# A change to a kernel

A Trainium2 kernel in raw Bass. Each change is traced through the code before it is run; then its result is given, and at the end why.

## The inputs

From the reference program:

~~~python
D_MODEL = 1024
BATCH = 1
SEQ = 128
DEPTH = 2
DEC_BATCH = 1
DEC_SEQ = 512
PAST_LEN = 128
GRID_W = 64
N_BRANCH = 4
BRANCH_W = 256
CONV_W = 3
GQA_HEADS = 4
GQA_KV_HEADS = 2
GQA_GROUP = GQA_HEADS // GQA_KV_HEADS
GQA_HEAD_DIM = 64
RET_HEADS = 4
RET_KEY_DIM = 64
RET_VAL_DIM = 64
RET_CHUNK = 128
DIFF_HEADS = 4
DIFF_HEAD_DIM = 32
Q_BLOCK = 128
ROPE_THETA = 10000.0
EPS = 1e-6
GQA_Q_W = GQA_HEADS * GQA_HEAD_DIM
GQA_KV_W = GQA_KV_HEADS * GQA_HEAD_DIM
RET_QK_W = RET_HEADS * RET_KEY_DIM
RET_V_W = RET_HEADS * RET_VAL_DIM
DIFF_QK_W = DIFF_HEADS * 2 * DIFF_HEAD_DIM
DIFF_V_W = DIFF_HEADS * 2 * DIFF_HEAD_DIM
IN_WIDTHS = (
    BRANCH_W, BRANCH_W, BRANCH_W, BRANCH_W,
    GQA_Q_W, GQA_KV_W, GQA_KV_W, BRANCH_W,
    RET_QK_W, RET_QK_W, RET_V_W, BRANCH_W,
    DIFF_QK_W, DIFF_QK_W, DIFF_V_W, BRANCH_W,
)
IN_W = sum(IN_WIDTHS)
kernel_name = "hybrid_prefix_diffusion_step"
~~~

The reference program's inputs, by name, type and shape:

~~~text
x_prompt: float32 [1, 128, 1024]
x_sample: float32 [1, 512, 1024]
cache_gqa_k: float32 [1, 2, 128, 2, 64]
cache_gqa_v: float32 [1, 2, 128, 2, 64]
cache_diff_k: float32 [1, 2, 128, 4, 2, 32]
cache_diff_v: float32 [1, 2, 128, 4, 64]
state_ret: float32 [1, 2, 2, 4, 64, 64]
c: float32 [1, 1024]
c_ctx: float32 [1024]
w_ada: float32 [2, 1024, 3072]
b_ada: float32 [2, 3072]
norm_gain: float32 [2, 1024]
w_in: float32 [2, 1024, 3840]
conv_w: float32 [2, 3, 256]
gqa_q_gain: float32 [2, 64]
gqa_k_gain: float32 [2, 64]
ret_decay: float32 [2, 2, 4]
diff_lambda: float32 [2, 4, 32]
diff_norm_gain: float32 [2, 64]
w_branch: float32 [2, 4, 256, 1024]
w_mgate: float32 [2, 1024, 4096]
w_out: float32 [2, 1024, 1024]
final_gain: float32 [1024]
~~~

## The kernel

This version passes the check below. Parts that the changes do not touch are left out, as marked.

~~~python
import math
from contextlib import ExitStack
import concourse.bass as bass
import concourse.mybir as mybir
from concourse.alu_op_type import AluOpType as ALU
ACT = mybir.ActivationFunctionType
AX = mybir.AxisListType
F32 = mybir.dt.float32
F32R = mybir.dt.float32r
P = 128
DM = 1024
KT = DM // P
DEPTH = 2
NT = 5
TOK = NT * P
HALF = TOK // 2
GRID_W = 64
RAW = 2
EARLY = 6
EARLY_SLOTS = [2, 3, 4, 5, 1]
CW = 256
WK = KT + 2
EPS = 1e-6
KEYS = 5 * P
CTX_KEYS = 5
O_SCALE = 2.0 ** -30
LAMBDA_INIT = [0.8 - 0.6 * math.exp(-0.3 * l) for l in range(DEPTH)]
A_BG, A_CG, A_IN, A_GATE = 0, 256, 512, 768
B_Q, B_KV, B_GATE = 1024, 1280, 1536
C_Q, C_K, C_V, C_GATE = 1792, 2048, 2304, 2560
D_Q, D_K, D_V, D_GATE = 2816, 3072, 3328, 3584
R_GAIN, R_BADA, R_CONV, R_CTX, R_C, R_END = 0, 16, 64, 76, 84, 92
C_ID, C_ONE, C_RF, C_GF, C_RB, C_GB, C_POS, C_HALF, C_END = 0, 128, 256, 384, 512, 640, 768, 772, 780
ROPE_B, ROPE_D = 4 * 2 * 64, 4 * 2 * 32
class Step:
    def __init__(self, kind, l=0, br="", t=0, h=0, n=0, kt=0, what="", part=0, comps=(), src="", col=0, branch=None,
                 c=0, blk=0, half=0, j=0, pi=0, dest="", b=0, k=0, q=0, of=None):
        self.of = of
        self.kind, self.l, self.br, self.t, self.h, self.n, self.kt = kind, l, br, t, h, n, kt
        self.what, self.part, self.comps, self.src, self.col, self.branch = what, part, comps, src, col, branch
        self.c, self.blk, self.half, self.j, self.pi, self.dest, self.b, self.k, self.q = c, blk, half, j, pi, dest, b, k, q
def spread(main, side):
    out, at = [], 0
    for i, m in enumerate(main):
        out += m
        upto = (i + 1) * len(side) // len(main)
        for s in side[at:upto]:
            out += s
        at = upto
    return out
def staged(rows):
    n = max(g for g, _, _ in rows) + 1
    out = [[] for _ in range(n)]
    for g, _, steps in sorted(rows, key=lambda r: (r[0], r[1])):
        out[g] += steps
    return out
def key_groups(l, br):
    rows = []
    for i, kt in enumerate([0, CTX_KEYS, 1, 2, 3, 4]):
        rows.append((i, 5, [Step("cat", l=l, br=br, what="k", kt=kt)]))
        rows.append((i + 1, 0, [Step("turn", l=l, br=br, what="k", kt=kt)]))
    return staged(rows)
def query_groups(l, br):
    rows = []
    g = 0
    parts = 2 if br == "D" else 1
    for t in range(NT):
        for h in range(4):
            if br == "D" and h % 2 == 0:
                rows.append((g, 6, [Step("cat", l=l, br=br, what="q", t=t, part=h // 2)]))
                rows.append((g + 1, 0, [Step("turn", l=l, br=br, what="q", t=t, part=h // 2)]))
            if br == "B" and h == 0:
                rows.append((g, 6, [Step("cat", l=l, br=br, what="q", t=t, part=0)]))
                rows.append((g + 1, 0, [Step("turn", l=l, br=br, what="q", t=t, part=0)]))
            if br == "D" and t > 0:
                rows.append((g + 2, 9, [Step("map", l=l, br=br, t=t, h=h, comps=[0])]))
                rows.append((g + 3, 9, [Step("map", l=l, br=br, t=t, h=h, comps=[1])]))
                e = g + 3
                g += 2
            else:
                rows.append((g + 2, 9, [Step("map", l=l, br=br, t=t, h=h, comps=list(range(parts)))]))
                e = g + 2
                g += 1
            rows.append((e + 1, 10, [Step("comb", l=l, br=br, t=t, h=h)]))
            e += 2 if br == "B" or t == 0 else 3
            rows.append((e, 2, [Step("pt", l=l, br=br, t=t, h=h)]))
            if h % 2:
                rows.append((e + 1, 1, [Step("pv", l=l, br=br, t=t, h=h)]))
            if h == 3 and br == "D":
                rows.append((e + 2, 3, [Step("oturn", l=l, br=br, t=t)]))
                rows.append((e + 3, 11, [Step("onorm", l=l, br=br, t=t, part=0)]))
                rows.append((e + 5, 11, [Step("onorm", l=l, br=br, t=t, part=1)]))
                rows.append((e + 7, 3, [Step("yturn", l=l, br=br, t=t)]))
    return staged(rows)
# ... lines 95 to 112 left out
def make_plan():
    plan = []
    n_chunk = [0]
    def chunk(l, src, col, branch=None):
        c = Step("load", l=l, n=n_chunk[0], src=src, col=col, branch=branch)
        n_chunk[0] += 1
        return c
    def pieces(c):
        return [Step("split", l=c.l, n=c.n, part=i, of=c) for i in range(4 if c.branch is None else 5)]
    order = [0, 4, 1, 5, 2, 6, 3, 7]
    early = [Step("asplit", l=0, c=c, q=1) for c in order]
    later = [(l, g, kh) for l, g in ((0, 4), (0, 5), (1, 0), (1, 1), (1, 2), (1, 3), (1, 4), (1, 5)) for kh in range(2)]
    for l in range(DEPTH):
        phases = []
        def ysplits(br):
            return [Step("ysplit", l=l, br=br, half=h) for h in range(2)]
        def tok(src, col, dest):
            c = chunk(l, src, col)
            return c, [[Step("ztok", l=l, n=c.n, t=t, dest=dest)] for t in range(NT)]
        def feat(col, dest):
            c = chunk(l, "w_in", col)
            return c, [[Step("zfeat", l=l, n=c.n, blk=b, half=h, dest=dest)] for b in range(2) for h in range(2)]
        def gates(i, pi, q):
            c = chunk(l, "w_mgate", i * DM + q * CW, branch=i)
            return c, [[Step("gate", l=l, n=c.n, blk=b, half=h),
                        Step("branch", l=l, n=c.n, blk=b, half=h, j=2 * q + b, pi=pi)]
                       for b in range(2) for h in range(2)]
        p1 = [tok("w_in", D_K, "dk"), tok("w_in", D_Q, "dq")]
        pa = [feat(A_CG, "cg"), feat(A_IN, "in")]
        p2 = [tok("w_in", D_V, "dv"), feat(D_GATE, "gate"), feat(A_GATE, "agate"), feat(A_BG, "bg")]
        p3 = [gates(0, 0, q) for q in range(4)]
        p4 = [tok("w_in", B_KV, "bkv"), tok("w_in", B_Q, "bq"), feat(B_GATE, "gate")]
        p5 = [gates(3, 1, q) for q in range(4)]
        p6 = [tok("w_in", C_K, "ck"), tok("w_in", C_Q, "cq"), tok("w_in", C_V, "cv"), feat(C_GATE, "gate")]
        p7 = [gates(1, 2, q) for q in range(4)]
        p8 = [gates(2, 3, q) for q in range(4)]
        p9 = []
        for q in range(4):
            c = chunk(l, "w_out", q * CW)
            p9.append((c, [[Step("out", l=l, n=c.n, t=t, q=q)] for t in range(NT)]))
        def units(ch):
            out = []
            for c, us in ch:
                for k, u in enumerate(us):
                    out += [[("chunk", c, 2, 1)] * (k == 0) + [Step("pass", l=l, n=c.n, q=0, of=u[0])], [Step("pass", l=l, n=c.n, q=1, of=u[0])], u]
            return out
        def pair(two):
            (ck, _), (cq, _) = two
            k, q = units(two[:1]), units(two[1:])
            k[0][0], q[0] = ("chunk", ck, 1, 1), q[0][1:]
            q[9] = [("chunk", cq, 1, 1)] + q[9]
            kt, qt = ([sum(x[3 * t:3 * t + 3], []) for t in range(NT)] for x in (k, q))
            out = [kt[0]]
            for t in range(NT - 1):
                out += [kt[t + 1], qt[t]]
            return out + [qt[NT - 1]]
        body = []
        u = units(p1)
        flat = lambda groups: [s for g in groups for s in g]
        if l == 0:
            def quarter(j):
                return [Step("adat", l=0, c=order[2 * j + 1]), Step("scales", l=0, part=j), Step("hquarter", l=0, part=j)]
            for i, c in enumerate(order):
# ... lines 176 to 182 left out
                if i == 7:
                    first = pieces(p1[0][0])
                    for piece in first:
                        piece.k = 1
                    body += first + [Step("lowpart", of=first[p]) for p in (0, 1)]
                body += [Step("hearly", l=0, t=1)] * (i == 4)
                body += [Step("ada", l=0, c=c, of=early[i])]
            body += [Step("xfirst", l=0, t=t) for t in (2, 3, 4)] + [*quarter(3), Step("lowpart", of=first[2]), Step("lowpart", of=first[3]), Step("hturn", l=0, t=1), Step("hstat", l=0, t=2), Step("xscale", l=0, t=2)]
        pr = pair(p1[:2])
        for i, unit in enumerate(pr):
            body += unit
            if l == 0 and i in (1, 3, 5):
                t = 2 + i // 2
                body += [Step("hturn", l=l, t=t)] + [Step("hstat", l=l, t=t + 1), Step("xscale", l=l, t=t + 1)] * (t + 1 < NT)
            if l > 0 and i in (2, 4):
                t = 2 + i // 2
                body += [Step("xscale", l=l, t=t + 1)] * (t + 1 < NT) + [Step("hturn", l=l, t=t)]
        body += [Step("decays")] * (l == 0)
        u = units(pa)
        for t in range(1, NT):
            u[2 * t - 1] = u[2 * t - 1] + [Step("vec", l=l, br="D", t=t, part=1)]
        if l == 0:
            for i in range(4 * DEPTH):
                u[8 + 2 * i] = u[8 + 2 * i] + [Step("mask", l=i // 4, h=i % 4)]
        body += flat(u[:3]) + spread(u[3:], key_groups(l, "D"))
        m = units(p2) + units(p3)
        bg = 15 + 2 * 12
        for i in range(6):
            m[1 + 2 * i] = m[1 + 2 * i] + [Step("conv", l=l, b=i // 3, part=i % 3)]
        for b in range(2):
            m[bg + 2 + 2 * b] = m[bg + 2 + 2 * b] + [Step("conv", l=l, b=b, part=3)]
        m[bg + 11] = m[bg + 11] + [Step("convend", l=l, b=b, half=h) for h in range(2) for b in range(2)] + ysplits("A")
        body += spread(m, query_groups(l, "D"))
        pr = pair(p4[:2])
        pr[0] = pr[0][:2] + ysplits("D") + pr[0][2:]
        for i, unit in enumerate(pr):
            body += unit
            t = i // 2 - 1 if i % 2 == 0 else NT - 1
            if i >= 2 and (i % 2 == 0 or i == 2 * NT - 1):
                body += [Step("vec", l=l, br="B", t=t - 1, part=1)] * (i == 2 * NT - 1)
                body += [Step("vec", l=l, br="B", t=t, part=0)]
            elif i >= 3:
                body += [Step("vec", l=l, br="B", t=i // 2 - 1, part=1)]
        m = units(p4[2:]) + units(p5)
        m[1] = m[1] + [Step("vec", l=l, br="B", t=NT - 1, part=1)]
        body += flat(m[:9]) + spread(m[9:], key_groups(l, "B") + query_groups(l, "B"))
        u = units(p6)
        u[0] = u[0] + ysplits("B")
        body += flat(u[:45])
        body += spread(u[45:] + units(p7), retention_groups(l))
        u = units(p8)
        u[0] = ysplits("C") + [Step("gate_out", l=l)] + u[0]
        for t in range(NT):
            u[2 + 7 * t] = u[2 + 7 * t] + [Step("xload", l=l, t=t)]
        for c in range(2):
            u[36 + 4 * c] = u[36 + 4 * c] + [Step("gate_in", l=l, c=c)]
        for t in range(2):
            u[45 + t] = u[45 + t] + [Step("msplit", l=l, t=t)]
        body += flat(u) + [Step("msplit", l=l, t=2)]
        u = units(p9)
        outs = [u[3 * i + 2][0] for i in range(4 * NT)]
        for i, s in enumerate(outs):
            at = 3 * (i + (s.q < 3)) + 2
            u[at] = u[at] + [Step("square", l=l, t=s.t, q=s.q, of=s)]
        for t in (3, 4):
            u[3 * (t - 3) + 2] = u[3 * (t - 3) + 2] + [Step("msplit", l=l, t=t)]
        body += flat(u[:45])
        for t in range(NT):
            turned = l + 1 < DEPTH and t >= 2
            body += [Step("xscale", l=l + 1, t=0)] * (turned and t == 2)
            body += flat(u[45 + 3 * t:48 + 3 * t])
            body += [Step("xscale", l=l + 1, t=t - 1), Step("hturn", l=l + 1, t=t - 2)] * turned
            if l + 1 < DEPTH:
                body += [Step("scales", l=l + 1)] * (t == 0) + [Step("hstat", l=l + 1, t=t)]
                body += [Step("xout", l=l, t=t)]
            else:
                body += [Step("ynorm", l=l, t=t - 1, part=0)] * (t > 0)
                body += [Step("ynorm", l=l, t=t - 1, part=1)] * (0 < t < NT - 1) + [Step("ystat", l=l, t=t)]
                body += [Step("ynorm", l=l, t=i, part=p) for i, p in ((t - 1, 1), (t, 0), (t, 1))] * (t == NT - 1)
        plan += body
    chunks = [e[1] for e in plan if isinstance(e, tuple)]
    nxt = {c.n: d for c, d in zip(chunks, chunks[1:])}
    out, due, passes = [], [], 0
    for e in plan:
        if isinstance(e, tuple):
            _, c, delay, gap = e
            if later and (c.branch in (1, 2) or (c.src == "w_in" and C_Q <= c.col < D_Q)):
                l, a, kh = later.pop(0)
                load = Step("asplit", l=l, c=a, half=kh)
                due.append((passes + delay + 1, load))
                due += [(passes + delay + 3 + i, Step("adav", l=l, c=a, half=kh, part=i, of=load)) for i in range(4)]
                due += [(passes + delay + (8 + i if len(later) != 4 else 17 + 2 * i), Step("adas", l=l, c=a, half=i)) for i in range(2 * kh)]
            if c.n in nxt:
                due.append((passes + delay, nxt[c.n]))
                for i, piece in enumerate(pieces(nxt[c.n])):
                    piece.k = 1
                    due += [(passes + delay + gap * i, piece), (passes + delay + gap * i + 1 * (delay > 1), Step("lowpart", of=piece))]
            continue
        out.append(e)
        if e.kind == "pass":
            passes += 1
            out += [s for at, s in due if at == passes]
            due = [(at, s) for at, s in due if at > passes]
    assert not later and not due
    return number(out)
def number(plan):
    n = dict.fromkeys(("big", "big_act", "out", "bk", "tg", "tp", "hturn", "to", "sc", "maps", "exps", "rscore",
                       "adat", "adav", "adas", "pieces", "raw", "pow", "es", "head", "comb", "cat", "hstat", "ysplit", "msplit", "mod",
                       "qturn", "kdecay", "qdecay", "ada", "asplit", "vec", "bkd"), 0)
    raw_total = [0] * EARLY
    chunk_used, first_piece = {}, {}
    pieces_of, es_turn, head_to, qslot_sc, last_big = {}, {}, {}, {}, {}
    raws, comb_of, v_tiles = {}, {}, {}
    for s in plan:
        k = s.kind
        s.before = dict(n)
        if k in ("load", "asplit"):
            s.slot = EARLY_SLOTS[n["asplit"] % 5] if s.q == 1 else n["raw"] % RAW
            s.last = raws.get(s.slot)
            raws[s.slot] = s
            raw_total[s.slot] += 32 if k == "load" and s.branch is not None else 16
            s.raw_target = raw_total[s.slot]
            n["raw"] += s.q != 1
            if k == "asplit":
                s.a = n["asplit"]
                n["asplit"] += 1
        if k == "split":
            s.rows = (2 * s.part, 2 * s.part + 2)
            s.used = chunk_used.get(s.n - 2)
            n["pieces"] += 1
            s.of.last_piece = s.piece = n["pieces"]
            if s.part == 0:
                first_piece[s.n] = n["pieces"] - 1
            pieces_of[s.n] = n["pieces"]
        if k == "adav":
            n["adav"] += 2
            s.of.last_use = n["adav"]
        if k == "adas":
            n["adas"] += 1
            s.sc_exp, s.sc_sm = n["exps"], n["rscore"]
        if k == "ada":
            s.a = n["ada"]
            n["ada"] += 1
            assert s.of.a == s.a
        if k in ("ztok", "zfeat", "gate", "out"):
            s.big = n["big"]
            s.bank = s.big % 2
            s.pieces = pieces_of[s.n]
            s.piece0 = first_piece[s.n] if s.n not in chunk_used else None
            s.bank_free = last_big.get(s.bank)
            n["big"] += 1
            chunk_used[s.n] = (n["big"], chunk_used.get(s.n, (0, 0))[1])
            if k == "out":
                n["out"] += 1
                last_big[s.bank] = ("out", n["out"])
            else:
                n["big_act"] += 1
                if k == "ztok" and s.dest in ("dv", "bkv"):
                    v_tiles[(s.l, "D" if s.dest == "dv" else "B", s.t)] = n["big_act"]
                last_big[s.bank] = ("act", n["big_act"])
        if k in ("branch", "ada"):
            s.bk_evac, s.bk_tg = n["bkd"], n["mod"]
            if k == "branch":
                s.bk = n["bk"]
                n["bk"] += 1
                chunk_used[s.n] = (chunk_used[s.n][0], n["bk"])
            if k == "branch" and s.pi == 0:
                n["mod"] = n["tg"]
            else:
                n["bkd"] += 1
        if k == "gate" or (k == "zfeat" and s.dest in ("gate", "agate")):
            s.tg = n["tg"]
            n["tg"] += 1
        if k == "branch":
            s.tg = n["tg"] - 1
            if s.pi == 0:
                n["mod"] = n["tg"]
        if k in ("turn", "pt", "hturn", "rturn") and not (k == "turn" and s.br == "B" and s.what == "q"):
            s.tp = n["tp"]
            s.tp_h = n["hturn"]
            n["tp"] += 1
        if k == "hturn":
            n["hturn"] += 1
        if k in ("pv", "oturn", "yturn", "delta", "rout", "adat") or (k == "turn" and s.br == "B" and s.what == "q"):
            s.to = n["to"]
            n["to"] += 1
        if k in ("map", "rscore"):
            s.sc = n["sc"]
            s.sc_exp, s.sc_sm = n["exps"], n["rscore"]
            n["sc"] += 1
            if k == "map":
                s.map = n["maps"]
                n["maps"] += 1
                s.exp = n["exps"]
                n["exps"] += len(s.comps)
                s.es = n["es"]
                n["es"] += len(s.comps)
                assert all(s.es + c < 4 or s.es + c - 4 in es_turn for c in range(len(s.comps)))
                s.e_free = [es_turn.get(s.es + c - 4, 0) for c in range(len(s.comps))]
            else:
                n["rscore"] += 1
        if k in ("comb", "pt", "pv"):
            mine = [m for m in plan if m.kind == "map" and (m.l, m.br, m.t, m.h) == (s.l, s.br, s.t, s.h)]
            s.es = mine[0].es
            s.exps = mine[-1].exp + len(mine[-1].comps)
        if k == "comb":
            n["comb"] += 1
            comb_of[(s.l, s.br, s.t, s.h)] = n["comb"]
        if k == "pt":
            s.head = n["head"]
# ... lines 393 to 418 left out
        if k in ("hstat", "onorm", "ystat", "vec"):
            if k in ("hstat", "ystat") or (k in ("onorm", "vec") and s.part == 0):
                n["pow"] += 1
            s.pow = n["pow"]
# ... lines 423 to 453 left out
def build(nc, t_in, t_out, x_mid, gate_rows):
    plan = make_plan()
    ctx = ExitStack()
    with ctx:
        def sb(name, shape, dt=F32):
            return ctx.enter_context(nc.sbuf_tensor(name, shape, dt))
        def bank(name, cols=512):
            return ctx.enter_context(nc.psum_tensor(name, [P, cols], F32))
        def sem(name):
            return ctx.enter_context(nc.semaphore(name))
        h_hi = sb("h_hi", [P, KT, TOK], F32R)
        h_lo = sb("h_lo", [P, KT, TOK], F32R)
        w_raw = sb("w_raw", [P, RAW, WK, CW])
        w_hi = sb("w_hi", [P, 2, WK, CW], F32R)
        w_lo = sb("w_lo", [P, 2, WK, CW], F32R)
        merged = sb("merged", [P, KT, TOK])
        za = sb("za", [P, NT, 512])
# ... lines 471 to 473 left out
        ada_sum = nc.alloc_sbuf_tensor_at("ada_sum", [P, 2, 512], F32, offset=k_at + 4 * 6 * P * 4)
        early_raw = nc.alloc_sbuf_tensor_at("early_raw", [P, 3, KT, CW], F32, offset=k_at)
        q_stack = sb("q_stack", [P, 2, 4, P], F32R)
        work = sb("work", [P, 4 * TOK + 2 * TOK + 1024])
# ... lines 478 to 482 left out
        rb = sb("rb", [P, 512])
        ada_rows = sb("ada_rows", [P, CW])
        o_s = sb("o_s", [P, 2, 256])
        cst = sb("cst", [P, 256])
# ... lines 487 to 512 left out
        E, PT, CAT = 0, 4 * TOK, 6 * TOK
# ... lines 514 to 521 left out
        def raw_slot(i):
            return w_raw[:, i, 0:KT, :] if i < RAW else early_raw[:, i - RAW, :, :] if i < 5 else mflat[:, 0:KT * CW].rearrange("p (k n) -> p k n", k=KT)
        def ada_half(s):
            return raw_slot(s.slot).rearrange("p (a b) n -> p a (b n)", b=2)
        def raw_rows(s):
            a, b = s.rows
            return raw_slot(s.of.slot)[:, a:b, :] if b <= KT else w_raw[:, s.of.slot, a:b, :]
        hf = [mflat[:, 2 * DM:3 * DM], mflat[:, 3 * DM:4 * DM]]
        squares = mflat[:, 4 * DM:5 * DM]
# ... lines 531 to 543 left out
        G = [bank("G0"), bank("G1")]
        BK = bank("BK")
        S = bank("S", 1024)
        TP = bank("TP", 1024)
        TO = bank("TO")
# ... lines 549 to 556 left out
        state_in, gain_in = sem("state_in"), sem("gain_in")
        hi_done, lo_done = sem("hi_done"), sem("lo_done")
        big_done, big_evac, out_evac = sem("big_done"), sem("big_evac"), sem("out_evac")
        bk_done, bk_evac, tg_used = sem("bk_done"), sem("bk_evac"), sem("tg_used")
# ... lines 561 to 583 left out
        for s in plan:
            if s.kind == "vec" and s.part == 1 and (s.br, s.t) != ("D", 0):
                vec_index[(s.l, s.br, s.t)] = len(vec_index) + 1
        on_index, yt_index = {}, {}
        for s in plan:
            if s.kind == "onorm" and s.part == 1:
                on_index[(s.l, s.br, s.t)] = len(on_index) + 1
            if s.kind == "yturn":
                yt_index[(s.l, s.br, s.t)] = len(yt_index) + 1
        def raw_chunk(s):
            w = t_in["w_ada" if s.kind == "asplit" else s.src][s.l]
            col = s.c * CW if s.kind == "asplit" else s.col
            return w[:, col:col + CW].rearrange("(k p) c -> p k c", p=P)
        block = ctx.enter_context(nc.Block())
        @block.sync
        def _(sp):
# ... lines 600 to 606 left out
            for s in plan:
                if s.kind in ("load", "asplit"):
                    if s.last and s.last.kind == "load":
                        sp.wait_ge(lo_done, s.last.last_piece)
                    elif s.last and s.last.q == 1:
                        sp.wait_ge(ada_used, s.last.a + 1)
# ... lines 613 to 618 left out
                    sp.dma_start(raw_slot(s.slot), raw_chunk(s)).then_inc(raw_in[s.slot], 16)
                    if s.kind == "load" and s.branch is not None:
                        q = (s.col % DM)
                        sp.dma_start(w_raw[:, s.slot, KT:WK, :],
                                     t_in["w_branch"][s.l, s.branch][:, q:q + CW].rearrange("(k p) c -> p k c", p=P)
                                     ).then_inc(raw_in[s.slot], 16)
                    if s.kind == "load" and s.n == 1:
                        sp.dma_start(shape_c, t_in["consts"][:, C_RF:C_HALF]).then_inc(consts_in, 16)
                        sp.dma_start(lg[:, :, :, :].rearrange("p l a h -> p (l a h)"),
# ... lines 628 to 640 left out
        def _(pool):
# ... lines 642 to 644 left out
            for s in plan:
# ... lines 646 to 689 left out
                if s.kind == "gate_out":
                    pool.wait_ge(to_evac, s.before["to"])
                    pool.wait_ge(as_evac, s.before["adas"])
                    pool.wait_ge(tp_evac, s.before["tp"])
                    pool.wait_ge(cache_out, 16 * 6 * (s.l + 1))
# ... lines 695 to 718 left out
            pool.wait_ge(cache_out, 16 * 6 * DEPTH)
        def kv_view(br, what, src):
            if br == "D":
                c = catb.rearrange("p (m a b d) -> p m a b d", m=8, a=2, b=2)
                if what == "k":
                    x = src.rearrange("p (m d) -> p m d", m=8).unsqueeze(2).broadcast_to([P, 8, 2, 32])
                    return x, c[:, :, 0, :, :], c[:, :, 1, :, :]
                c = catb[:, 0:512].rearrange("p (m a b d) -> p m a b d", m=4, a=2, b=2)
                x = src.rearrange("p (m d) -> p m d", m=4).unsqueeze(2).broadcast_to([P, 4, 2, 32])
                return x, c[:, :, :, 0, :], c[:, :, :, 1, :]
            if what == "k":
                c = catb[:, 0:512].rearrange("p (g w r d) -> p g w r d", g=2, w=2, r=2)
                x = src[:, 0:P].rearrange("p (g d) -> p g d", g=2).unsqueeze(2).broadcast_to([P, 2, 2, 64])
                return x, c[:, :, 0, :, :], c[:, :, 1, :, :]
            c = catb[:, 0:512].rearrange("p (h w d) -> p h w d", h=4, w=2)
            return src.rearrange("p (h d) -> p h d", h=4), c[:, :, 0, :], c[:, :, 1, :]
        def cat_source(s):
            if s.what == "k":
                return kc[:, :] if s.kt == 0 else za[:, 0 if s.kt == CTX_KEYS else s.kt, 256:512]
            return za[:, s.t, 128 * s.part:128 * s.part + 128] if s.br == "D" else za[:, s.t, 0:256]
        def cat_tile(s):
            return s.t if s.what == "q" else 0 if s.kt == CTX_KEYS else s.kt
        def e_slot(i):
            return work[:, E + (i % 4) * TOK:E + (i % 4 + 1) * TOK]
        def p_slot(i):
            return work[:, PT + (i % 2) * TOK:PT + (i % 2 + 1) * TOK]
        def y_source(br):
            return merged[:, 2:4, :] if br == "A" else gy[:, :, :]
        A_SLOT = {"bg": 0, "cg": 2, "in": 4, "agate": 6}
        @block.scalar
        def _(act):
            steps = [0]
            def after(ins):
                steps[0] += 1
                ins.then_inc(act_step, 1)
                act.wait_ge(act_step, steps[0])
            act.wait_ge(cols_ready, 1)
            nc.scalar.activation(tanh_c, cols[:, R_CTX:R_END], ACT.Tanh, scale=0.5).then_inc(tanh_done, 1)
            for s in plan:
# ... lines 758 to 776 left out
                if k == "split":
                    act.wait_ge(raw_in[s.of.slot], s.of.raw_target)
                    if s.n >= 2:
                        for done, count in zip((big_done, bk_done), s.used):
# ... lines 781 to 790 left out
                elif k == "square":
                    act.wait_ge(x_added, s.of.before["out"] + 1)
                    act.wait_ge(yl_done, s.before["ysplit"])
                    act.wait_ge(sq_done, NT + s.of.before["out"])
                    nc.scalar.activation(gflat[:, 0:CW], x_res[s.t][:, s.q * CW:(s.q + 1) * CW], ACT.Square,
                                         accum_out=qsum[:, s.t, s.q:s.q + 1]).then_inc(sq_done, 1)
# ... lines 797 to 830 left out
                elif k in ("ztok", "zfeat", "gate"):
# ... lines 832 to 848 left out
                    if k == "ztok":
# ... lines 850 to 853 left out
                        else:
                            dst = {"dk": za[:, t, 256:512], "dq": za[:, t, 0:256], "dv": zv[:, t, :], "bq": za[:, t, 0:256],
                                   "ck": za[:, t, 256:512], "cq": za[:, t, 0:256], "cv": zv[:, t, :]}[s.dest]
                            scale = {"dq": 32 ** -0.5, "ck": 64 ** -0.5}.get(s.dest, 1.0)
                            nc.scalar.activation(dst, g[:, 0:CW], ACT.Copy, scale=scale).then_inc(big_evac, 1)
                    elif k == "zfeat":
                        half = slice(s.half * HALF, (s.half + 1) * HALF)
# ... lines 861 to 895 left out
                elif k == "map":
# ... lines 897 to 900 left out
                    for i, c in enumerate(s.comps):
# ... lines 902 to 909 left out
                        nc.scalar.activation(dst, src, ACT.Exp, bias=neg_max[:, col:col + 1],
                                             accum_out=e_sum[:, col:col + 1]).then_inc(exp_done, 1)
                elif k == "pt":
                    n = P if s.t == 0 else TOK
# ... lines 914 to 935 left out
        def _(dve):
            steps = [0]
            def after(*ins):
                for i in ins:
                    i.then_inc(dve_step, 1)
                steps[0] += len(ins)
                dve.wait_ge(dve_step, steps[0])
            V = nc.vector
            def ask_rstd(s, src, m, width, scratch, eps=EPS):
                after(V.tensor_tensor(scratch, src, src, ALU.mult))
                dve.wait_ge(pow_done, s.pow - 1)
                after(V.tensor_reduce(msq[:, 0:m], scratch, AX.X, ALU.add))
                V.tensor_scalar(st[:, 0:m], msq[:, 0:m], 1.0 / width, eps, ALU.mult, ALU.add).then_inc(pow_ask, 1)
# ... lines 949 to 959 left out
            for s in plan:
# ... lines 961 to 984 left out
                if k == "lowpart":
                    s = s.of
                    a, b = s.rows
                    dve.wait_ge(hi_done, s.piece)
                    V.tensor_tensor(w_lo[:, s.n % 2, a:b, :], raw_rows(s), w_hi[:, s.n % 2, a:b, :].bitcast(F32), ALU.subtract).then_inc(lo_done, 1)
                if k == "ada":
                    dve.wait_ge(ada_used, s.a + 1)
                    dve.wait_ge(to_done, s.before["to"])
                    V.tensor_copy(ada_rows[:, :], BK[:, 0:CW]).then_inc(bk_evac, 1)
                elif k == "adat":
                    dve.wait_ge(to_done, s.to + 1)
# ... lines 996 to 998 left out
                    V.tensor_tensor(m, m, cols[:, b0:b0 + 2].unsqueeze(2).broadcast_to([P, 2, 2]), ALU.add).then_inc(to_evac, 1)
                elif k == "adav":
                    dve.wait_ge(raw_in[s.of.slot], s.of.raw_target)
                    if s.half == 0 and s.part == 0:
                        dve.wait_ge(as_done, s.before["adas"])
                        dve.wait_ge(sc_done, s.before["sc"])
                    elif s.before["adav"]:
                        dve.wait_ge(ada_added, s.before["adav"])
                    row = ada_half(s.of)[:, s.part, :]
                    for c in range(2):
                        w = cond[:, 4 * s.half + s.part, c:c + 1]
                        if s.half == 0 and s.part == 0:
                            V.tensor_scalar(ada_sum[:, c, :], row, w, None, ALU.mult).then_inc(ada_added, 1)
                        else:
                            V.scalar_tensor_tensor(out=ada_sum[:, c, :], in0=row, scalar=w, in1=ada_sum[:, c, :],
                                                   op0=ALU.mult, op1=ALU.add).then_inc(ada_added, 1)
                elif k == "adas":
                    dve.wait_ge(as_done, s.before["adas"] + 1)
                    b0 = R_BADA + 24 * s.l + 4 * s.c
                    m = mod[:, s.l, 4 * s.c:4 * s.c + 4, s.half:s.half + 1]
                    after(V.tensor_reduce(m, S[:, 512 * s.half:512 * s.half + 512].rearrange("p (b n) -> p b n", b=4), AX.X, ALU.add))
                    V.tensor_tensor(m, m, cols[:, b0:b0 + 4].unsqueeze(2), ALU.add).then_inc(as_evac, 1)
                elif k == "scales":
                    dve.wait_ge(to_evac, s.before["to"])
                    if s.l > 0:
                        dve.wait_ge(as_evac, s.before["adas"])
                        dve.wait_ge(hh_done, NT * s.l)
                    a, b = (0, KT) if s.l else (2 * s.part, 2 * s.part + 2)
# ... lines 1027 to 1076 left out
                elif k == "zfeat" and s.dest in ("gate", "agate"):
# ... lines 1078 to 1080 left out
                    V.scalar_tensor_tensor(out=dst, in0=tg[:, s.tg % 2, :], scalar=1.0, in1=dst, op0=ALU.add,
                                           op1=ALU.mult).then_inc(tg_used, 1)
                elif k == "branch":
                    half = slice(s.half * HALF, (s.half + 1) * HALF)
                    dve.wait_ge(bk_done, s.bk + 1)
# ... lines 1086 to 1156 left out
                elif k == "map":
                    dve.wait_ge(sc_done, s.sc + 1)
                    col, n = s.es % 8, len(s.comps)
                    if s.t == 0:
                        V.tensor_reduce(neg_max[:, col:col + n], S[:, :].rearrange("p (a n) -> p a n", a=2)[:, 0:n, 0:P], AX.X, ALU.max,
                                        negate=True).then_inc(max_ready, 1)
                    else:
                        V.tensor_reduce(neg_max[:, col:col + 1], S[:, :].rearrange("p (a n) -> p a n", a=2)[:, :, 0:HALF], AX.XY, ALU.max,
                                        negate=True).then_inc(max_ready, 1)
                elif k == "comb":
                    col, n = s.es % 8, P if s.t == 0 else TOK
                    inv = e_inv[:, s.t % 2, s.h, :]
                    dve.wait_ge(exp_done, s.exps)
                    if s.br == "B":
                        after(V.reciprocal(inv[:, 0:1], e_sum[:, col:col + 1]))
                        V.tensor_scalar(e_slot(s.es)[:, 0:n], e_slot(s.es)[:, 0:n], inv[:, 0:1], None, ALU.mult).then_inc(comb_done, 1)
                        continue
                    r = ratio[:, s.h:s.h + 1]
                    after(V.reciprocal(inv, e_sum[:, col:col + 2]))
                    after(V.scalar_tensor_tensor(out=r, in0=e_sum[:, col:col + 1], scalar=inv[:, 1:2],
                                                 in1=neg_lam[:, s.l:s.l + 1], op0=ALU.mult, op1=ALU.mult))
                    V.scalar_tensor_tensor(out=e_slot(s.es)[:, 0:n], in0=e_slot(s.es + 1)[:, 0:n], scalar=r, in1=e_slot(s.es)[:, 0:n],
# ... lines 1179 to 1225 left out
                elif k == "delta":
                    dve.wait_ge(tp_done, s.before["tp"])
                    dve.wait_ge(to_done, s.to + 1)
                    src = TO[:, 0:256].rearrange("p (h n) -> p h n", h=4)
                    if s.t == 0:
                        V.tensor_copy(ctx_state, src).then_inc(to_evac, 1)
                    else:
                        c = s.t - 1
                        todo = ([(0, 64, c + 1)] if c < 3 else []) + ([(64, 128, c - 1)] if c > 0 else [])
                        for a, b, to in todo:
                            ins = V.tensor_copy(states[a:b, to, :, :], src[a:b, :, :])
                        ins.then_inc(to_evac, 1)
                elif k == "scan":
# ... lines 1239 to 1267 left out
                elif k == "out":
# ... lines 1269 to 1271 left out
                    if s.before["out"] >= 2:
                        dve.wait_ge(x_added, s.before["out"] - 1)
                    half = slice(s.q * CW, (s.q + 1) * CW)
                    tmp = ra[:, CW * (s.big % 2):CW * (s.big % 2 + 1)]
                    V.tensor_tensor(tmp, G[s.bank][:, 0:CW], gate_bc[:, 0 if s.t == 0 else 1, half], ALU.mult).then_inc(out_evac, 1)
                    dve.wait_ge(out_evac, s.before["out"] + 1)
                    V.tensor_tensor(x_res[s.t][:, half], x_res[s.t][:, half], tmp, ALU.add).then_inc(x_added, 1)
# ... lines 1279 to 1290 left out
        def _(pe):
            mm = nc.tensor.matmul
            def tp_free(s):
                if s.tp:
                    pe.wait_ge(tp_evac, s.tp)
                if s.tp_h:
                    pe.wait_ge(h_half, s.tp_h)
# ... lines 1298 to 1300 left out
            for s in plan:
                k = s.kind
                if k in ("pass", "ztok", "zfeat", "gate", "out"):
                    i = s.q if k == "pass" else 2
                    if k == "pass":
                        s = s.of
                        k = "main"
                    if i == 0 and s.bank_free:
                        pe.wait_ge(big_evac if s.bank_free[0] == "act" else out_evac, s.bank_free[1])
                    if s.kind == "ztok" and s.dest in ("dk", "dq"):
                        pe.wait_ge(hl_done if i else hh_done, NT * s.l + s.t + 1)
                    elif s.kind == "out":
                        pe.wait_ge(ml_done if i else mh_done, NT * s.l + s.t + 1)
                    else:
                        pe.wait_ge(hl_done, NT * (s.l + 1))
                    pe.wait_ge(hi_done, s.pieces if s.piece0 is None or i else s.piece0 + 1)
                    w = s.n % 2
                    token = s.kind in ("ztok", "out")
                    g = G[s.bank]
                    if token:
                        t = slice(s.t * P, (s.t + 1) * P)
                        order = [(h_hi, w_hi), (h_lo, w_hi), (h_hi, w_lo)]
                    else:
                        half = slice(s.half * HALF, (s.half + 1) * HALF)
                        c = slice(s.blk * P, (s.blk + 1) * P)
                        order = [(w_hi, h_hi), (w_hi, h_lo), (w_lo, h_hi)]
                    a, b = order[i]
                    if i == 2:
                        pe.wait_ge(lo_done, s.pieces if s.piece0 is None else s.piece0 + 1)
                    for kt in range(KT):
                        first, last = i == 0 and kt == 0, i == 2 and kt == KT - 1
                        if s.piece0 is not None and kt in (2, 4, 6) and i != 1:
                            pe.wait_ge(lo_done if i else hi_done, s.piece0 + kt // 2 + 1)
                        if token:
                            ins = mm(g[:, 0:CW], a[:, kt, t], b[:, w, kt, :], start=first, stop=last)
                        else:
                            ins = mm(g[:, 0:HALF], a[:, w, kt, c], b[:, kt, half], start=first, stop=last)
                    if i == 2:
                        ins.then_inc(big_done, 1)
                if k == "branch":
                    if s.bk_evac:
                        pe.wait_ge(bk_evac, s.bk_evac)
                    if s.bk_tg:
                        pe.wait_ge(tg_used, s.bk_tg)
                    pe.wait_ge(yl_done, s.before["ysplit"] - 1 + s.half)
                    half = slice(s.half * HALF, (s.half + 1) * HALF)
                    c = slice(s.blk * P, (s.blk + 1) * P)
                    w = s.n % 2
                    for i, (a, b) in enumerate([(w_hi, y_hi), (w_hi, y_lo), (w_lo, y_hi)]):
                        for kt in range(2):
                            ins = mm(BK[:, 0:HALF], a[:, w, KT + kt, c], b[:, kt, half], start=i == 0 and kt == 0, stop=i == 2 and kt == 1)
                    ins.then_inc(bk_done, 1)
                if k == "ada":
                    if s.bk_evac:
                        pe.wait_ge(bk_evac, s.bk_evac)
                    if s.bk_tg:
                        pe.wait_ge(tg_used, s.bk_tg)
                    pe.wait_ge(raw_in[s.of.slot], s.of.raw_target)
                    raw = raw_slot(s.of.slot)
                    for kt in range(KT):
                        r = 32 * (kt % 4)
                        ins = mm(BK[r:r + 32, 0:CW], cond_w[:, 2 * kt:2 * kt + 32], raw[:, kt, :], start=kt < 4, stop=kt >= 4, tile_position=(0, r))
                    ins.then_inc(ada_used, 1)
                elif k == "adat":
                    if s.to:
                        pe.wait_ge(to_evac, s.to)
                    pe.wait_ge(bk_evac, s.before["bkd"])
                    for b in range(2):
                        ins = nc.tensor.transpose(TO[:, b * P:(b + 1) * P], ada_rows[:, b * P:(b + 1) * P], ident)
                    ins.then_inc(to_done, 1)
                elif k == "adas":
                    if s.sc_exp:
                        pe.wait_ge(exp_done, s.sc_exp)
                    if s.sc_sm:
                        pe.wait_ge(sm_done, s.sc_sm)
                    if s.before["adas"] >= 2:
                        pe.wait_ge(as_evac, s.before["adas"] - 1)
                    pe.wait_ge(ada_added, s.before["adav"])
                    for b in range(4):
                        ins = nc.tensor.transpose(S[:, 512 * s.half + b * P:512 * s.half + (b + 1) * P], ada_sum[:, s.half, b * P:(b + 1) * P], ident)
                    ins.then_inc(as_done, 1)
                elif k == "hearly":
                    pe.wait_ge(xs_done, s.t + 1)
                    for kt in range(KT):
                        ins = nc.tensor.transpose(S[:, kt * P:(kt + 1) * P], x_scaled(0, s.t)[:, kt * P:(kt + 1) * P], ident)
                    ins.then_inc(tp_done, 1)
                elif k == "hturn" and (s.l, s.t) != (0, 1):
                    tp_free(s)
                    pe.wait_ge(xs_done, s.l * NT + s.t + 1)
                    for kt in range(KT):
                        at = kt // 2 + 4 * (kt % 2) if (s.l, s.t) == (0, 0) else kt
# ... lines 1392 to 1405 left out
                elif k == "map":
                    if s.sc_exp:
                        pe.wait_ge(exp_done, s.sc_exp)
                    if s.sc_sm:
                        pe.wait_ge(sm_done, s.sc_sm)
                    if s.before["adas"]:
                        pe.wait_ge(as_evac, s.before["adas"])
                    pe.wait_ge(to_evac if s.br == "B" else tp_evac, s.q_need)
                    if s.br == "B" and s.t == 0 and s.h == 0:
# ... lines 1415 to 1433 left out
                elif k == "pv":
# ... lines 1435 to 1441 left out
                    for i, vt in enumerate(tiles):
                        for c in range(2):
                            v = 64 * (s.h - 1 + c) if s.br == "D" else 64 * (s.h // 2)
                            ins = mm(TO[64 * c:64 * c + 64, 0:P], zv[:, vt, v:v + 64], p_slot(s.head + c)[:, i * P:(i + 1) * P],
                                     start=i == 0, stop=i == len(tiles) - 1, tile_position=(0, 64 * c))
                    ins.then_inc(to_done, 1)
                elif k == "oturn":
# ... lines 1449 to 1465 left out
                elif k == "rturn":
                    tp_free(s)
                    pe.wait_ge(qdec_done, NT * s.l + s.t + 1)
                    for i in range(8):
                        src = catb[:, i * P:(i + 1) * P] if i < 4 else za[:, s.t, (i - 4) * P:(i - 3) * P]
                        ins = nc.tensor.transpose(TP[:, i * P:(i + 1) * P], src, ident)
                    ins.then_inc(tp_done, 1)
                elif k == "rscore":
                    if s.sc_exp:
                        pe.wait_ge(exp_done, s.sc_exp)
                    if s.sc_sm:
                        pe.wait_ge(sm_done, s.sc_sm)
                    if s.before["adas"]:
                        pe.wait_ge(as_evac, s.before["adas"])
                    pe.wait_ge(tp_evac, s.before["tp"])
                    for h in range(4):
# ... lines 1482 to 1499 left out
INS = ["x_prompt", "x_sample", "cache_gqa_k", "cache_gqa_v", "cache_diff_k", "cache_diff_v", "state_ret", "c", "c_ctx",
       "w_ada", "b_ada", "norm_gain", "w_in", "conv_w", "gqa_q_gain", "gqa_k_gain", "ret_decay", "diff_lambda",
       "diff_norm_gain", "w_branch", "w_mgate", "w_out", "final_gain"]
OUTS = [("y_prompt", (1, P, DM)), ("y_sample", (1, 4 * P, DM)), ("gqa_k", (1, DEPTH, P, 2, 64)), ("gqa_v", (1, DEPTH, P, 2, 64)),
        ("diff_k", (1, DEPTH, P, 4, 2, 32)), ("diff_v", (1, DEPTH, P, 4, 64)), ("state", (1, DEPTH, 2, 4, 64, 64))]
# ... lines 1505 to 1524 left out
def kernel(**inputs):
# ... lines 1526 to 1531 left out
    t_in = {n: nc.dram_tensor("in_" + n, a.shape, F32, kind="ExternalInput").ap() for n, a in arrays.items()}
    t_out = {n: nc.dram_tensor("out_" + n, shape, F32, kind="ExternalOutput").ap() for n, shape in OUTS}
    x_mid = nc.dram_tensor("x_mid", (NT * P, DM), F32, kind="Internal").ap()
    gate_rows = nc.dram_tensor("gate_rows", (DEPTH, 2, DM), F32, kind="Internal").ap()
# ... lines 1536 to 1539 left out
~~~

## The check

Each version is built for the chip and then run in the instruction-level simulator with its race detector on. The run must end, and the outputs must be finite and agree with the reference within bounds. A version can fail by a data race, a semaphore race, a deadlock, NaN or inf, wrong values, a read of memory that it has not written, or a refusal by the build. The simulator fills memory that was never written with NaN and refuses most reads of bytes that still belong to an earlier tile. The race detector takes semaphore waits and drains, with what follows from them, as order. Queue order serves between TensorE's matmuls and transposes, except in the row-tile case below; on another engine it does not order a compute instruction's write after an earlier compute instruction's read, whatever the distance. It also counts as data races, when nothing orders them, two engines on one PSUM bank and 32-partition quadrant, reads included; two matmuls from different row tiles of one tiling mode into one bank and quadrant; and two Pool instructions in which different Q7 cores both read or both write the same 16 partitions, the cores being counted from each operand's start partition. A wait on an engine's compute instruction covers its earlier compute instructions. Most reads of SBUF or PSUM bytes last written under another tensor's name are refused, padding included.

## Change 1, to the kernel above

~~~diff
--- before.py
+++ after.py
@@ -225,7 +225,7 @@
                 body += [Step("vec", l=l, br="B", t=i // 2 - 1, part=1)]
         m = units(p4[2:]) + units(p5)
         m[1] = m[1] + [Step("vec", l=l, br="B", t=NT - 1, part=1)]
-        body += flat(m[:9]) + spread(m[9:], key_groups(l, "B") + query_groups(l, "B"))
+        body += flat(m[:12]) + spread(m[12:], key_groups(l, "B") + query_groups(l, "B"))
         u = units(p6)
         u[0] = u[0] + ysplits("B")
         body += flat(u[:45])
@@ -266,12 +266,14 @@
     for e in plan:
         if isinstance(e, tuple):
             _, c, delay, gap = e
-            if later and (c.branch in (1, 2) or (c.src == "w_in" and C_Q <= c.col < D_Q)):
+            host = (c.src == "w_in" and C_Q <= c.col < D_Q) or c.branch == 1 or \
+                (c.branch == 2 and c.col % (2 * CW) == 0) or (c.src == "w_out" and c.col < 2 * CW)
+            if later and host:
                 l, a, kh = later.pop(0)
                 load = Step("asplit", l=l, c=a, half=kh)
                 due.append((passes + delay + 1, load))
-                due += [(passes + delay + 3 + i, Step("adav", l=l, c=a, half=kh, part=i, of=load)) for i in range(4)]
-                due += [(passes + delay + (8 + i if len(later) != 4 else 17 + 2 * i), Step("adas", l=l, c=a, half=i)) for i in range(2 * kh)]
+                due += [(passes + 7 + 1 * i, Step("adav", l=l, c=a, half=kh, part=i, of=load)) for i in range(4)]
+                due += [(passes + 13 + i, Step("adas", l=l, c=a, half=i)) for i in range(2 * kh)]
             if c.n in nxt:
                 due.append((passes + delay, nxt[c.n]))
                 for i, piece in enumerate(pieces(nxt[c.n])):
@@ -344,6 +346,7 @@
             s.bk_evac, s.bk_tg = n["bkd"], n["mod"]
             if k == "branch":
                 s.bk = n["bk"]
+                s.pieces = pieces_of[s.n]
                 n["bk"] += 1
                 chunk_used[s.n] = (chunk_used[s.n][0], n["bk"])
             if k == "branch" and s.pi == 0:
@@ -1343,6 +1346,7 @@
                     if s.bk_tg:
                         pe.wait_ge(tg_used, s.bk_tg)
                     pe.wait_ge(yl_done, s.before["ysplit"] - 1 + s.half)
+                    pe.wait_ge(lo_done, s.pieces)
                     half = slice(s.half * HALF, (s.half + 1) * HALF)
                     c = slice(s.blk * P, (s.blk + 1) * P)
                     w = s.n % 2
~~~

### Trace

1. The hunks in order.
   - Hunk 1 moves the start of the B key and query side work from `m[9:]` to `m[12:]`.
   - Hunk 2 changes which chunks host an `asplit`, and moves `adav` and `adas`. It touches `w_raw` slots, `raw_in`, `ada_sum`, the two banks of S, `ada_added`, `as_done`, `as_evac` and `mod`.
   - Hunk 3 gives `branch` a `pieces` count.
   - Hunk 4 adds `pe.wait_ge(lo_done, s.pieces)` before the BK matmuls.

2. Hunk 1. `units(p4[2:])` is one feature chunk: 4 units of 3 entries, so `m[:12]` is exactly B_GATE. The 16 units of p5 leave 48 main entries. Key groups give 7 entries. B queries have last g=19, `pt` at 23 and `pv` at 24, so 25. That makes 32 side entries over 48, in unchanged mutual order. `vec` t=4 part 1 stays in `m[1]`, before them, and `ysplits("B")` stays after. Starting later moves no consumer ahead of a producer, and `number` recomputes the counts.

3. Does every `later` item find a host? There are 8×2=16 items. Layer 0 hosts: four C chunks, four branch 1, branch 2 at cols 2048 and 2560, and w_out at 0 and 256, which is 12. The C chunks of layer 1 take the remaining 4. The final assert holds.

4. Is `mod` ready for `scales` of layer 1? (1,3) half 1 is hosted by w_out q=1, starting at pass X. Its `adas` come at X+13 and X+14. q=1 and q=2 take 10 passes each, and `scales` follows the first q=3 unit, at X+22. DVE waits `as_evac` for both. `gate_out` needs (l,4) and (l,5), whose last `adas` fall at C_GATE+13 and +14, inside p7. Both are in time.

5. Raw slots, with the chunk tuple giving delay 2, gap 1. The next load is at +2, its splits at +2..+6, lowparts +3..+7, `asplit` +3, `adav` +7..+10. Consecutive 8-pass hosts: load slot 0, asplit slot 1. The next load at +10 needs lowparts through +7. The next asplit at +11 needs `adav` through +10. Neither waits on later plan work.

6. Non-host chunks in p8 shift the parity. q0: load slot 0, asplit 1. q1: load slot 0, prior lowparts at q0+7. q2: load slot 1, whose previous user is q0's asplit, consumed at q0+10. Then asplit slot 0 at q2+3, whose previous load's lowparts ended at q1+7, which is q2-1. q3: load slot 1. w_out q0: load slot 0, asplit slot 1, with prior lowparts at q3+6. All stay plan-earlier, and targets come from `raw_total`. The printed load branch waits `lo_done`; the wait after a later asplit is left out.

7. Could an `adav` overwrite `ada_sum` before its transposes? Half 1 ends at +10 and `adas` is at +13, +14. The next host, 8 passes on, starts half 0 at +15, with `dve.wait_ge(as_done, s.before["adas"])`. Ten-pass chunks leave more room. Later parts wait `ada_added`, and the transposes wait `ada_added` too. The pair is ordered both ways.

8. S in the moved positions. `adas` waits `exp_done`, `sm_done` and, from the third on, `as_evac`. `rscore` and `map` wait `as_evac`. The halves are separate 2 KiB banks, so PE on one and DVE on the other do not meet, as the Trainium skill's PSUM page defines collisions by bank and quadrant. p9 has no map or score.

9. Does `ada_sum`, placed over the key area, live too long? Formerly the last `adas` fell at p9+11 and p9+13; now at p9+23 and +24. Between them the printed steps include `out` and `square` (into `gflat`), already running earlier during the old live range. `xscale` and `hturn` start in q=3, at p9+30 or later. Layer 1 keys come later still. The declarations of some aliases are left out.

10. Is `cond` still held? `adav` already ran in layer 1 C chunks, so it outlives w_out of layer 0.

11. Hunks 3 and 4. All five pieces are numbered before the chunk's first gate. Their lowparts end at +7 of the preceding chunk, before its successor's branches. The target can be met, and it covers rows `KT:WK` of `w_lo`. DVE's lowparts do not depend on this branch, so no cycle forms.

12. Forecast: no fault is found. The riskiest access is the half-0 `adav` at +15 over `ada_sum` just after the `adas` at +14; the `as_done` wait closes it. Remaining doubt lies in the unseen aliases and the unseen `asplit` reuse wait.

Verdict before the run: it passes the check (chance of passing: 88 in 100).

### Result

The version passed the check. It also gave the right result on a Trainium2 chip.

## Why change 1 passed

A near version failed with a data race:

~~~text
RaceCondition: Single-core race (core 0)
READ(w_lo) without proper synchronization with prior op WRITE(w_lo) which is DVE instruction #449, but this READ is only synchronized with DVE instructions through #447.
Prior Instruction I-4728 : DVE TensorTensor wait:S[hi_done]>=69 out=[dt.float32r@w_lo_set+4608:[[5120, 128], [1, 512]]] in=[dt.float32@w_raw_set+4608:[[5120, 128], [1, 512]], dt.float32@w_hi_set+4608:[[5120, 128], [1, 512]]] op=AluOpType.subtract  update:S[lo_done]++1
[cut]
~~~

From that version to this one:

~~~diff
--- before.py
+++ after.py
@@ -347,4 +347,5 @@
             if k == "branch":
                 s.bk = n["bk"]
+                s.pieces = pieces_of[s.n]
                 n["bk"] += 1
                 chunk_used[s.n] = (chunk_used[s.n][0], n["bk"])
@@ -1346,4 +1347,5 @@
                         pe.wait_ge(tg_used, s.bk_tg)
                     pe.wait_ge(yl_done, s.before["ysplit"] - 1 + s.half)
+                    pe.wait_ge(lo_done, s.pieces)
                     half = slice(s.half * HALF, (s.half + 1) * HALF)
                     c = slice(s.blk * P, (s.blk + 1) * P)
~~~

The place that could most easily have broken is the first `branch` of the first p5 chunk.

The near version lacks `pe.wait_ge(lo_done, s.pieces)` and fails. The written operand, `w_lo_set+4608` with 512 elements, is slot 1 (2560) plus 2048: rows `KT:WK`. `hi_done>=69` marks piece 69, the fifth piece of that chunk (64 pieces precede it). `branch` reads those rows. The message does not name the reader, but the only wait that the repair adds stands before the matmuls of `branch`.

For a chunk's first unit, `gate` waits `lo_done` at `s.piece0 + 1` and then up to `s.piece0 + 4`, so the fifth lowpart is never waited for. `bk_evac` and `tg_used` reach back only to DVE work before this chunk's lowparts. The new wait covers the fifth piece. The code and the message decide this: the matmul must wait for the DVE write it reads.

In the kernel before the change, `spread(m[9:], ...)` put three side groups ahead of that branch, with two `turn` steps on PE. With `m[12:]` one group comes first, holding only a `cat`. The waits of `turn` are left out, so that protection is likely. Later p5 chunks wait `bk_evac` for the evacuation of the preceding branch, which stands in the plan after their fifth lowpart.

The trace in hindsight. The forecast was right. Step 11 decides: it sees that the new wait "covers rows `KT:WK` of `w_lo`" and can be met. It does not show that the gate's waits stop at the fourth piece, so the need for the wait went unseen. Step 2 recounts the spread but does not notice that the later start takes the `turn` steps from before the first p5 branch. Step 12 put the main risk at `ada_sum` instead. Steps 6, 9 and 12 leave the unseen aliases and the unseen `asplit` reuse wait open; the clean simulator run settles these for the checker, and the chip run gave the right result.

To carry over. When side work is moved away from a consumer, check whether its waits were the only order between the consumer and a late-written piece; here the gate's piecewise `lo_done` waits stop one piece short of what `branch` reads.
